# A change to a kernel

A Trainium2 kernel in Tile for eight cores. Each change is traced through the code before it is run; then its result is given, and at the end why.

## The inputs

From the reference program:

~~~python
D_MODEL = 1024
BATCH = 1
SEQ = 2048
DEPTH = 1
CHUNK = 64
D_MIX = D_MODEL
D_ATT = D_MIX // 2
N_ATT_HEADS = 8
ATT_HEAD_DIM = D_ATT // N_ATT_HEADS
LEFT_CHUNKS = 8
BAND = (LEFT_CHUNKS + 1) * CHUNK
REL_CLIP = 128
D_GLA_V = D_MIX - D_ATT
N_GLA_HEADS = 4
D_GLA_K = D_GLA_V // 2
GLA_HEAD_K = D_GLA_K // N_GLA_HEADS
GLA_HEAD_V = D_GLA_V // N_GLA_HEADS
GLA_LOW_RANK = 16
GLA_TAU = 16.0
D_PLE = 256
LN_EPS = 1e-5
RMS_EPS = 1e-6
DEEPNORM_ALPHA = (2.0 * DEPTH) ** 0.25
DEEPNORM_BETA = (8.0 * DEPTH) ** -0.25
D_IN_PROJ = 4 * D_ATT + 2 * D_GLA_K + 2 * D_GLA_V + GLA_LOW_RANK
kernel_name = "hymba_chunked_attn_gla_deepnorm"
_first_inputs = setup_float32
_narrow_inputs = setup_float32
~~~

The reference program's inputs, by name, type and shape, before any split over the cores:

~~~text
x: bfloat16 [1, 2048, 1024]
p: bfloat16 [1, 1, 2048, 256]
ln_in_g: bfloat16 [1024]
ln_in_b: bfloat16 [1024]
w_in: bfloat16 [1, 1024, 3600]
w_gla_gate: bfloat16 [1, 16, 256]
b_gla_gate: bfloat16 [1, 256]
rel_bias: bfloat16 [1, 8, 257]
gla_norm_g: bfloat16 [1, 4, 128]
w_out: bfloat16 [1, 1024, 1024]
w_ple: bfloat16 [1, 256, 1024]
w_ple_gate: bfloat16 [1, 1024, 1024]
b_ple_gate: bfloat16 [1, 1024]
ln_g: bfloat16 [1, 1024]
ln_b: bfloat16 [1, 1024]
~~~

## The kernel

This version passes the check below. Parts that the changes do not touch are left out, as marked.

~~~python
import ml_dtypes
import numpy as np
import concourse.bass as bass
import concourse.tile as tile
from concourse import mybir
from concourse.libnrt import (
    PhysicalAddress,
    get_dma_mask_from_physical,
    logical_to_physical_core_id,
)
BF = mybir.dt.bfloat16
F32 = mybir.dt.float32
AF = mybir.ActivationFunctionType
ALU = mybir.AluOpType
ET = mybir.EngineType
GROUPS = [list(range(8))]
ALPHA = 2.0 ** 0.25
# ... lines 18 to 20 left out
    rows = ("core_a", "core_b", "hbm")
# ... lines 22 to 50 left out
def kernel(tc: tile.TileContext, ins: dict, outs: list) -> None:
    nc = tc.nc
    out = outs[0].rearrange("b (r t p) d -> b r t p d", r=8, t=2, p=128)[0]
    V, A, G, T, SP = nc.vector, nc.scalar, nc.gpsimd, nc.tensor, nc.sync
    ident_d = nc.inline_tensor(np.eye(128).astype(bf16), "c_ident")
    flip_d = nc.inline_tensor(np.eye(128)[::-1].astype(bf16), "c_flip")
    mask_d = nc.inline_tensor(_mask_table(), "c_mask")
    s_i = np.arange(128)[:, None] % 64
    t_i = np.arange(128)[None, :] % 64
    tri_d = nc.inline_tensor((t_i >= s_i).astype(np.int32), "c_tri")
    before = np.repeat((np.arange(8)[None, :] < np.arange(8)[:, None]).astype(np.float32)[:, None, :], 128, axis=1)
    before_d = nc.inline_tensor(before, "c_before")
    w_in = ins["w_in"].rearrange("b (k p) c -> b p k c", p=128)[0]
    w_out_d = ins["w_out"].rearrange("b (k p) c -> b p k c", p=128)[0]
    w_g_d = ins["w_ple_gate"].rearrange("b (k p) c -> b p k c", p=128)[0]
    w_p_d = ins["w_ple"].rearrange("b (k p) c -> b p k c", p=128)[0]
    with (
# ... lines 68 to 71 left out
        tc.tile_pool(name="dr", bufs=1, space=bass.MemoryType.DRAM) as dr,
    ):
        def big():
            return ps.tile([128, 1024], F32, name="big")
        def mm():
            return ps.tile([128, 512], F32, name="mm")
        def ptile():
            return ps.tile([128, 1024], BF, name="pt")
        sp_pid = SP.partition_id()
        PE_ONLY = {ET.PE}
        x_sb = cst.tile([128, 2, 1024], BF, name="x_sb")
        xr = ins["x"].rearrange("b (t p) d -> b p t d", p=128)[0]
        p_sb = cst.tile([128, 2, 256], BF, name="p_sb")
        ident = cst.tile([128, 128], BF, name="ident")
        flip = cst.tile([128, 128], BF, name="flip")
        rel_sb = cst.tile([8, 257], BF, name="rel_sb")
# ... lines 88 to 103 stand in the diff
            for i in range(parts):
                SP.dma_start(
                    out=w[:, i * step:(i + 1) * step, :],
                    in_=src[:, i * step:(i + 1) * step, c0:c0 + n],
                )
            return w
        wA = cst.tile([128, 8192], BF, name="wA")
# ... lines 111 to 179 stand in the diff
                T.matmul(dst, lhsT=w[:, k, c0:c0 + 128], rhs=hT[:, k, :], start=(k == 0), stop=(k == 7))
        def proj_row(dst, w, t, n=512):
            for k in range(8):
                T.matmul(dst, lhsT=hT[:, k, t * 128:(t + 1) * 128], rhs=w[:, k, 0:n], start=(k == 0), stop=(k == 7))
        def v_rows(t):
            m = mm()
            proj_row(m[:], w_av, t)
            V.tensor_copy(
                kv[:, 2, 1024 + t * 520:1024 + (t + 1) * 520].rearrange("p (h e) -> p h e", e=65)[:, :, 0:64],
# ... lines 189 to 233 stand in the diff
                    for i in range(2):
# ... lines 235 to 240 stand in the diff
                dsts = [ph[(me + 1) % 8], ph[(me + 2) % 8]]
                tr = []
                for d, m_, b in zip(dsts, _halo_engines(ph[me], dsts), (1, 0)):
                    pa = PhysicalAddress.from_phys(d)
                    tr.append(bass.RemoteDMATransfer(
                        dma_engine_mask=m_, srcs=[kv[:, 2, :]],
                        dsts=[bass.Dst(kv[:, b, :], rid=pa.rid, pnc=pa.pnc, write_sem=sem_kv.sem)],
                    ))
                cc.remote_dma_fused(tr)
                inc = 0
                for back in (1, 2):
                    s = (me - back) % 8
# ... lines 253 to 258 stand in the diff
            glr = cst.tile([128, 256], BF, name="glr")
            az = cst.tile([128, 512], F32, name="az")
            zm = cst.tile([128, 512], F32, name="zm")
# ... lines 262 to 265 left out
            st = cst.tile([128, 258], F32, name="st")
            Dc = cst.tile([128, 2, 4], F32, name="Dc")
            kc = cst.tile([128, 2, 256], BF, name="kc")
            ka = cst.tile([128, 2, 256], BF, name="ka")
            kd = cst.tile([128, 2, 256], BF, name="kd")
            gv = cst.tile([128, 2, 512], BF, name="gv")
            aq = cst.tile([128, 4, 256], BF, name="aq")
            sga = cst.tile([128, 2, 512], BF, name="sga")
            gsg = cst.tile([128, 2, 512], BF, name="gsg")
            kdr = cst.tile([128, 2, 2, 128], BF, name="kdr")
            mix = [cst.tile([128, 1024], BF, name=f"mix{t}") for t in range(2)]
            def gates(t, w, dst):
                m = mm()
                proj_row(m[:], w, t)
                th = wk.tile([128, 512], BF, name="th")
                A.activation(th[:], m[:], AF.Tanh, scale=0.5)
                V.scalar_tensor_tensor(dst, th[:], 1.0, m[:], op0=ALU.add, op1=ALU.mult)
            man = tc.manual_schedule(engines=PE_ONLY)
            man.__enter__()
# ... lines 285 to 293 stand in the diff
            for c in range(2):
                sl = slice(c * 256, (c + 1) * 256)
                A.activation(az[:, sl], m[:, sl], AF.Abs, bias=bgla[:, c:c + 1])
                V.tensor_scalar(zm[:, sl], m[:, sl], bgla[:, c:c + 1], 0.0, op0=ALU.add, op1=ALU.min)
            A.activation(az[:], az[:], AF.Exp, scale=-1.0)
            A.activation(az[:], az[:], AF.Ln, bias=1.0)
# ... lines 300 to 311 left out
            for c in range(4):
                G.tensor_tensor(Pc[:, :, c + 1], Pc[:, :, c], Le[:, :, c], op=ALU.add)
            for a in range(2):
                G.tensor_tensor(
                    Lin[:, a * 256:(a + 1) * 256].rearrange("p (c t) -> p c t", t=64),
                    L[:, a * 256:(a + 1) * 256].rearrange("p (c t) -> p c t", t=64),
# ... lines 318 to 418 stand in the diff
                    a, hh = h // 2, h % 2
                    oh = o[:, h * 128:(h + 1) * 128]
                    T.matmul(oh, lhsT=att[:, 2 * t + a, hh, :], rhs=gv[:, t, h * 128:(h + 1) * 128], start=True, stop=False)
                    for par in range(2):
                        c = 2 * t + par
                        if c:
                            T.matmul(
                                o[par * 64:par * 64 + 64, h * 128:(h + 1) * 128],
                                lhsT=qf[:, a, hh, c * 64:(c + 1) * 64], rhs=Sb[c][:, a * 128:(a + 1) * 128],
                                start=False, stop=False)
                    T.matmul(oh, lhsT=qi[:, a, hh, t * 128:(t + 1) * 128], rhs=Sinb[:, a * 128:(a + 1) * 128], start=False, stop=True)
                ss = wk.tile([128, 4], F32, name="ss")
                for h in range(4):
                    junk = wk.tile([128, 128], BF, name="junk")
                    A.activation(junk[:], o[:, h * 128:(h + 1) * 128], AF.Square, accum_out=ss[:, h:h + 1])
                k2 = (2 * ALPHA) ** 2
                G.tensor_scalar(ss[:], ss[:], k2 / 128, 1e-6 * k2, op0=ALU.mult, op1=ALU.add)
                rs = wk.tile([128, 4], F32, name="rs")
                G.tensor_tensor(rs[:], ss[:], mhalf[:], op=ALU.pow)
                for h in range(4):
                    V.scalar_tensor_tensor(
                        mix[t][:, 512 + h * 128:512 + (h + 1) * 128], o[:, h * 128:(h + 1) * 128], rs[:, h:h + 1],
# ... lines 441 to 447 stand in the diff
                c0 = hp * 256
                for hh in range(2):
                    pr = slice(hh * 64, hh * 64 + 64)
                    lhs = aq[pr, hp, t * 128:(t + 1) * 128]
                    T.matmul(ss[hh][:, 0:512].rearrange("p (b u) -> p b u", b=2), lhsT=lhs, rhs=kv[pr, t:t + 2, c0:c0 + 256], start=True, stop=False)
                for hh in range(2):
                    pr = slice(hh * 64, hh * 64 + 64)
# ... lines 455 to 465 left out
            def att_softmax(i):
                t, hp = pairs[i]
                pbs = []
                for hh in range(2):
# ... lines 470 to 473 left out
                    A.activation(pb[:], sn[:], AF.Exp, scale=-1.0, bias=nm[:])
                    pbs.append(pb)
                live[i] = pbs
            def att_values(i):
                t, hp = pairs[i]
                kts = [0, 1, 2, 3, 4] if t == 0 else [2, 3, 4, 5, 1]
# ... lines 480 to 485 stand in the diff
                    for j in range(5):
                        T.transpose(pt[:, j * 128:(j + 1) * 128], live[i][hh][:, j * 128:(j + 1) * 128], ident[:])
                    pT = wk.tile([128, 5, 128], BF, name="pT")
                    pf = pT[:].rearrange("p j q -> p (j q)")
                    if hh == 0:
                        V.tensor_copy(pf, pt[:, 0:640])
# ... lines 492 to 561 stand in the diff
                mv = wk.tile([128, 2], F32, name="mv")
                V.bn_aggr(mv[:], st6[:, 0:parts, :])
                eps1 = wk.tile([128, 1], F32, name="eps1")
                V.tensor_scalar(eps1[:], mv[:, 1:2], 1e-5, None, op0=ALU.add)
                rstd = wk.tile([128, 1], F32, name="rstd")
                if t == 0:
                    G.tensor_tensor(rstd[:], eps1[:], mhalf[:, 0:1], op=ALU.pow)
                else:
# ... lines 570 to 646 stand in the diff
~~~

## The check

Each version is built for the chip and then run in the instruction-level simulator with its race detector on. The run must end, and the outputs must be finite and agree with the reference within bounds. A version can fail by a data race, a semaphore race, a deadlock, NaN or inf, wrong values, a read of memory that it has not written, or a refusal by the build. The simulator fills memory that was never written with NaN and refuses most reads of bytes that still belong to an earlier tile. Tile gives a tile its slot at its first write; tiles of one tag take their slots in the order in which the code first writes them, while other ready work may be reordered; a deadlock over slots is found when the kernel is built.

## Change 1, to the kernel above

~~~diff
--- before.py
+++ after.py
@@ -88,16 +88,19 @@
         SP.dma_start(out=x_sb[:, 0, :], in_=xr[:, 0, :])
         A.dma_start(out=x_sb[:, 1, :], in_=xr[:, 1, :])
         A.dma_start(out=ident[:], in_=ident_d[:, :])
-        A.dma_start(out=p_sb[:], in_=ins["p"].rearrange("a b (t p) d -> a b p t d", p=128)[0, 0])
-        A.dma_start(out=rel_sb[:], in_=ins["rel_bias"][0])
+        mhalf = cst.tile([128, 4], F32, name="mhalf")
         lng_b = cst.tile([128, 8], BF, name="lng_b")
         lnb_b = cst.tile([128, 8], BF, name="lnb_b")
+        lng = cst.tile([128, 8], F32, name="lng")
+        lnb = cst.tile([128, 8], F32, name="lnb")
+        wgate = cst.tile([128, 256], BF, name="wgate")
+        bgla_b = cst.tile([128, 2], BF, name="bgla_b")
+        bgla = cst.tile([128, 2], F32, name="bgla")
+        G.memset(mhalf[:], -0.5)
         G.dma_start(out=lng_b[:], in_=ins["ln_in_g"].rearrange("(k p) -> p k", p=128))
         G.dma_start(out=lnb_b[:], in_=ins["ln_in_b"].rearrange("(k p) -> p k", p=128))
-        lng = cst.tile([128, 8], F32, name="lng")
-        lnb = cst.tile([128, 8], F32, name="lnb")
-        G.tensor_copy(lng[:], lng_b[:])
-        G.tensor_copy(lnb[:], lnb_b[:])
+        A.activation(lng[:], lng_b[:], AF.Copy)
+        A.activation(lnb[:], lnb_b[:], AF.Copy)
         def wload(name, src, c0, n, k=8, parts=2, view=None):
             w = view if view is not None else cst.tile([128, k, n], BF, name=name)
             step = k // parts
@@ -111,69 +114,36 @@
         wB = cst.tile([128, 8192], BF, name="wB")
         def half(w, i):
             return w[:, i * 4096:(i + 1) * 4096].rearrange("p (k c) -> p k c", k=8)
-        w_pl = wload("w_pl", w_p_d, 0, 1024, k=2, parts=1)
         w_av = wload("", w_in, 1024, 512, view=half(wA, 1))
         w_ak = wload("", w_in, 512, 512, view=half(wA, 0))
-        wgate = cst.tile([128, 256], BF, name="wgate")
-        G.memset(wgate[:], 0.0)
-        G.dma_start(out=wgate[112:128, :], in_=ins["w_gla_gate"][0])
-        bgla_b = cst.tile([128, 2], BF, name="bgla_b")
-        G.dma_start(out=bgla_b[:], in_=ins["b_gla_gate"].rearrange("b (k p) -> b p k", p=128)[0])
-        bgla = cst.tile([128, 2], F32, name="bgla")
-        G.tensor_copy(bgla[:], bgla_b[:])
-        A.dma_start(out=flip[:], in_=flip_d[:, :])
-        tri = cst.tile([128, 128], mybir.dt.int32, name="tri")
-        A.dma_start(out=tri[:], in_=tri_d[:, :])
-        rev = cst.tile([8, 384], BF, name="rev")
-        far = cst.tile([8, 1], F32, name="far")
-        G.tensor_copy(far[:], rel_sb[:, 256:257])
-        G.tensor_scalar(rev[:, 128:384], rel_sb[:, 255::-1], far[:], None, op0=ALU.subtract)
-        G.memset(rev[:, 0:128], 0.0)
-        rev_d = dr.tile([8, 384], BF, name="rev_d")
-        A.dma_start(out=rev_d[:], in_=rev[:])
-        toe = cst.tile([128, 8, 256], BF, name="toe")
-        rv = rev_d[:]
-        A.dma_start(out=toe[:], in_=bass.AP(rv.tensor, rv.offset, [[1, 128], [384, 8], [1, 256]]))
         w_gg = wload("w_gg", w_in, 3072, 528)
         w_gqk = wload("", w_in, 2048, 512, view=half(wB, 0))
         w_gv = wload("", w_in, 2560, 512, view=half(wB, 1))
         w_aq = wload("w_aq", w_in, 0, 512)
-        w_ag = wload("w_ag", w_in, 1536, 512)
+        tri = cst.tile([128, 128], mybir.dt.int32, name="tri")
+        rev = cst.tile([8, 384], BF, name="rev")
+        far = cst.tile([8, 1], F32, name="far")
+        rev_d = dr.tile([8, 384], BF, name="rev_d")
+        toe = cst.tile([128, 8, 256], BF, name="toe")
+        brow = cst.tile([128, 1024], BF, name="brow")
+        e0 = cst.tile([128, 128], BF, name="e0")
+        scanm = cst.tile([128, 512], BF, name="scanm")
         maskt = cst.tile([128, 2, 640], BF, name="maskt")
-        SP.dma_start(
-            out=maskt[:],
-            in_=mask_d[bass.ds(sp_pid, 1), :, :].rearrange("a p (t u) -> (a p) t u", t=2),
-        )
         beforet = cst.tile([128, 8], F32, name="beforet")
-        SP.dma_start(out=beforet[:], in_=before_d[bass.ds(sp_pid, 1), :, :].rearrange("a p j -> (a p) j"))
         gn_bc = cst.tile([128, 512], BF, name="gn_bc")
         lg_bc = cst.tile([128, 1024], BF, name="lg_bc")
         lb_bc = cst.tile([128, 1024], BF, name="lb_bc")
-        brow = cst.tile([128, 1024], BF, name="brow")
-        SP.dma_start(out=gn_bc[:], in_=ins["gla_norm_g"].rearrange("b h d -> b (h d)").to_broadcast([128, 512]))
-        G.memset(brow[:], 0.0)
-        SP.dma_start(out=brow[0:1, :], in_=ins["b_ple_gate"][:, :])
-        e0 = cst.tile([128, 128], BF, name="e0")
-        G.memset(e0[:], 0.0)
-        G.memset(e0[0:1, :], 1.0)
-        mhalf = cst.tile([128, 4], F32, name="mhalf")
-        G.memset(mhalf[:], -0.5)
-        scanm = cst.tile([128, 512], BF, name="scanm")
-        G.memset(scanm[:], 1.0)
-        G.memset(scanm[:].rearrange("p (c t) -> p c t", t=64)[:, :, 0:1], 0.0)
         kv = cst.tile([128, 3, 2064], BF, name="kv")
-        G.memset(kv[:, 2, 1024:2064].rearrange("p (n e) -> p n e", e=65)[:, :, 64:65], 1.0)
-        recv = dr.tile([2, 8, 128, 1024], BF, name="recv")
+        recv0 = dr.tile([128, 8, 1024], BF, name="recv0")
+        recv1 = cst.tile([128, 8, 1024], BF, name="recv1")
         every = cst.tile([128, 8, 258], F32, name="every")
         qf = cst.tile([128, 2, 2, 256], BF, name="qf")
         qa = cst.tile([128, 2, 2, 256], BF, name="qa")
         qi = cst.tile([128, 2, 2, 256], BF, name="qi")
         att = cst.tile([128, 4, 2, 128], BF, name="att")
-        for z in (qf, qa, qi, att):
-            G.memset(z[:], 0.0)
         xh = cst.tile([128, 2, 1024], BF, name="xh")
         hT = cst.tile([128, 8, 256], BF, name="hT")
-        ple = cst.tile([128, 2, 1024], BF, name="ple")
+        ple = xh
         pTT = cst.tile([128, 2, 256], BF, name="pTT")
         def proj_ch(dst, w, c0):
             for k in range(8):
@@ -189,45 +159,49 @@
                 m[:].rearrange("p (h e) -> p h e", e=64),
             )
         with tc.collective(
-            replica_groups=GROUPS, shared_outs=[kv[:], every[:], recv[:]], sems=4
+            replica_groups=GROUPS, shared_outs=[kv[:], every[:], recv0[:], recv1[:]], sems=5
         ) as cc:
-            sem_kv, sem_st, sem_o0, sem_o1 = cc.sems
-            for t in range(2):
-                st6 = wk.tile([128, 2, 6], F32, name="st6")
-                for i in range(2):
-                    V.bn_stats(st6[:, i, :], x_sb[:, t, i * 512:(i + 1) * 512])
-                mv = wk.tile([128, 2], F32, name="mv")
-                V.bn_aggr(mv[:], st6[:])
-                eps1 = wk.tile([128, 1], F32, name="eps1")
-                V.tensor_scalar(eps1[:], mv[:, 1:2], 1e-5, None, op0=ALU.add)
-                sd = wk.tile([128, 1], F32, name="sd")
-                A.activation(sd[:], eps1[:], AF.Sqrt)
-                rstd = wk.tile([128, 1], F32, name="rstd")
-                V.reciprocal(rstd[:], sd[:])
-                V.tensor_scalar(xh[:, t, :], x_sb[:, t, :], mv[:, 0:1], rstd[:], op0=ALU.subtract, op1=ALU.mult)
-            with tc.manual_schedule(engines=PE_ONLY):
-                pt = ptile()
-                ptv = pt[:, 0:512].rearrange("p (k r) -> p k r", k=2)
-                for k in range(2):
-                    for t in range(2):
-                        T.transpose(ptv[:, k, t * 128:(t + 1) * 128], p_sb[:, t, k * 128:(k + 1) * 128], ident[:])
-                A.activation(pTT[:].rearrange("p k r -> p (k r)"), pt[:, 0:512], AF.Copy, scale=0.5)
+            sem_kv, sem_st, sem_o0, sem_o1, sem_o2 = cc.sems
+            with tc.manual_schedule(engines={ET.PE, ET.DVE, ET.Pool}):
+                G.memset(wgate[:], 0.0)
+                G.dma_start(out=rel_sb[:], in_=ins["rel_bias"][0])
+                G.dma_start(out=bgla_b[:], in_=ins["b_gla_gate"].rearrange("b (k p) -> b p k", p=128)[0])
+                mvs, rstds = [], []
                 for t in range(2):
-                    for n in range(2):
-                        m = mm()
-                        for k in range(2):
-                            T.matmul(m[:], lhsT=pTT[:, k, t * 128:(t + 1) * 128], rhs=w_pl[:, k, n * 512:(n + 1) * 512], start=(k == 0), stop=(k == 1))
-                        A.activation(ple[:, t, n * 512:(n + 1) * 512], m[:], AF.Copy)
-                for t in range(2):
-                    pt = ptile()
-                    for k in range(8):
-                        T.transpose(pt[:, k * 128:(k + 1) * 128], xh[:, t, k * 128:(k + 1) * 128], ident[:])
-                    for k in range(8):
-                        dst, src = hT[:, k, t * 128:(t + 1) * 128], pt[:, k * 128:(k + 1) * 128]
-                        if k % 2:
-                            A.activation(dst, src, AF.Identity, bias=lnb[:, k:k + 1], scale=lng[:, k:k + 1])
-                        else:
-                            V.tensor_scalar(dst, src, lng[:, k:k + 1], lnb[:, k:k + 1], op0=ALU.mult, op1=ALU.add)
+                    st6 = wk.tile([128, 2, 6], F32, name="st6")
+                    for i in range(2):
+                        V.bn_stats(st6[:, i, :], x_sb[:, t, i * 512:(i + 1) * 512])
+                    mv = wk.tile([128, 2], F32, name="mv")
+                    V.bn_aggr(mv[:], st6[:])
+                    eps1 = wk.tile([128, 1], F32, name="eps1")
+                    V.tensor_scalar(eps1[:], mv[:, 1:2], 1e-5, None, op0=ALU.add)
+                    rstd = wk.tile([128, 1], F32, name="rstd")
+                    G.tensor_tensor(rstd[:], eps1[:], mhalf[:, 0:1], op=ALU.pow)
+                    mvs.append(mv)
+                    rstds.append(rstd)
+                G.dma_start(out=wgate[112:128, :], in_=ins["w_gla_gate"][0])
+                G.memset(kv[:, 2, 1024:2064].rearrange("p (n e) -> p n e", e=65)[:, :, 64:65], 1.0)
+                def xh_t(t):
+                    V.tensor_scalar(xh[:, t, :], x_sb[:, t, :], mvs[t][:, 0:1], rstds[t][:], op0=ALU.subtract, op1=ALU.mult)
+                def ln_evac(t, k):
+                    dst, src = hT[:, k, t * 128:(t + 1) * 128], pts[t][:, k * 128:(k + 1) * 128]
+                    if k % 2:
+                        A.activation(dst, src, AF.Identity, bias=lnb[:, k:k + 1], scale=lng[:, k:k + 1])
+                    else:
+                        V.tensor_scalar(dst, src, lng[:, k:k + 1], lnb[:, k:k + 1], op0=ALU.mult, op1=ALU.add)
+                pts = [ptile(), ptile()]
+                xh_t(0)
+                for k in range(8):
+                    T.transpose(pts[0][:, k * 128:(k + 1) * 128], xh[:, 0, k * 128:(k + 1) * 128], ident[:])
+                for k in range(4):
+                    ln_evac(0, k)
+                xh_t(1)
+                for k in range(4, 8):
+                    ln_evac(0, k)
+                for k in range(8):
+                    T.transpose(pts[1][:, k * 128:(k + 1) * 128], xh[:, 1, k * 128:(k + 1) * 128], ident[:])
+                for k in range(8):
+                    ln_evac(1, k)
                 v_rows(0)
                 for j in range(2):
                     m = mm()
@@ -235,6 +209,26 @@
                         proj_ch(m[:, i * 256:(i + 1) * 256], w_ak, (2 * j + i) * 128)
                     A.activation(kv[:, 2, j * 512:(j + 1) * 512], m[:], AF.Copy)
                 v_rows(1)
+            G.tensor_copy(bgla[:], bgla_b[:])
+            G.tensor_copy(far[:], rel_sb[:, 256:257])
+            G.tensor_scalar(rev[:, 128:384], rel_sb[:, 255::-1], far[:], None, op0=ALU.subtract)
+            G.memset(rev[:, 0:128], 0.0)
+            G.memset(scanm[:], 1.0)
+            G.memset(scanm[:].rearrange("p (c t) -> p c t", t=64)[:, :, 0:1], 0.0)
+            SP.dma_start(out=rev_d[:], in_=rev[:])
+            rv = rev_d[:]
+            SP.dma_start(out=toe[:], in_=bass.AP(rv.tensor, rv.offset, [[1, 128], [384, 8], [1, 256]]))
+            SP.dma_start(out=flip[:], in_=flip_d[:, :])
+            SP.dma_start(
+                out=maskt[:],
+                in_=mask_d[bass.ds(sp_pid, 1), :, :].rearrange("a p (t u) -> (a p) t u", t=2),
+            )
+            w_ag = wload("w_ag", w_in, 1536, 512)
+            SP.dma_start(out=tri[:], in_=tri_d[:, :])
+            SP.dma_start(out=gn_bc[:], in_=ins["gla_norm_g"].rearrange("b h d -> b (h d)").to_broadcast([128, 512]))
+            SP.dma_start(out=p_sb[:], in_=ins["p"].rearrange("a b (t p) d -> a b p t d", p=128)[0, 0])
+            w_pl = wload("w_pl", w_p_d, 0, 1024, k=2, parts=1)
+            SP.dma_start(out=beforet[:], in_=before_d[bass.ds(sp_pid, 1), :, :].rearrange("a p j -> (a p) j"))
             for arm in tc.SwitchCoreId([ET.Pool], n=256):
                 ph = _phys(arm)
                 me = arm.logical % 8
@@ -253,6 +247,12 @@
                     to = [ph[(s + 1) % 8], ph[(s + 2) % 8]]
                     inc += _halo_engines(ph[s], to)[back - 1].bit_count()
                 cc.wait_inc(sem_kv, inc, acquire=[kv[:, 0:2, :]])
+            for z in (qf, qa, qi, att):
+                G.memset(z[:], 0.0)
+            G.memset(brow[:], 0.0)
+            G.memset(e0[:], 0.0)
+            G.memset(e0[0:1, :], 1.0)
+            SP.dma_start(out=brow[0:1, :], in_=ins["b_ple_gate"][:, :])
             SP.dma_start(out=lg_bc[:], in_=ins["ln_g"][:, :].to_broadcast([128, 1024]))
             SP.dma_start(out=lb_bc[:], in_=ins["ln_b"][:, :].to_broadcast([128, 1024]))
             w_ou = wload("", w_out_d, 0, 1024, view=wA[:].rearrange("p (k c) -> p k c", k=8))
@@ -285,9 +285,12 @@
             m = mm()
             proj_ch(m[:, 0:256], w_gg, 400)
             A.activation(glr[:], m[:, 0:256], AF.Copy)
-            mkq = big()
+            gk32 = cst.tile([128, 512], F32, name="gk32")
+            gq32 = cst.tile([128, 512], F32, name="gq32")
+            m = mm()
             for c in range(2):
-                proj_ch(mkq[:, c * 256:(c + 1) * 256], w_gqk, 256 + c * 128)
+                proj_ch(m[:, c * 256:(c + 1) * 256], w_gqk, 256 + c * 128)
+            A.activation(gk32[:], m[:], AF.Copy)
             m = mm()
             for c in range(2):
                 T.matmul(m[:, c * 256:(c + 1) * 256], lhsT=wgate[:, c * 128:(c + 1) * 128], rhs=glr[:], start=True, stop=True)
@@ -318,101 +321,116 @@
                     Pc[:, a, 0:4].unsqueeze(2).to_broadcast([128, 4, 64]), op=ALU.add)
             A.activation(st[:, 256:258], Pc[:, :, 4], AF.Exp, scale=1 / 16)
             A.activation(ein[:], Lin[:], AF.Exp, scale=1 / 16)
+            m = mm()
+            for c in range(2):
+                proj_ch(m[:, c * 256:(c + 1) * 256], w_gqk, c * 128)
+            A.activation(gq32[:], m[:], AF.Copy, scale=0.125)
             for t in range(2):
                 m = mm()
                 proj_row(m[:], w_gv, t)
                 A.activation(gv[:, t, :], m[:], AF.Copy)
-            for c in range(2):
-                proj_ch(mkq[:, 512 + c * 256:512 + (c + 1) * 256], w_gqk, c * 128)
             w_pg = wload("", w_g_d, 0, 1024, view=wB[:].rearrange("p (k c) -> p k c", k=8))
             for j in range(2):
                 m = mm()
                 for i in range(2):
                     proj_ch(m[:, i * 256:(i + 1) * 256], w_aq, (2 * j + i) * 128)
                 A.activation(aq[:, 2 * j:2 * j + 2, :].rearrange("p a r -> p (a r)"), m[:], AF.Copy, scale=0.125)
-            V.tensor_tensor(kd[:].rearrange("p a r -> p (a r)"), mkq[:, 0:512], ekd[:], op=ALU.mult)
-            V.tensor_tensor(kc[:].rearrange("p a r -> p (a r)"), mkq[:, 0:512], enL[:], op=ALU.mult)
-            V.tensor_tensor(ka[:].rearrange("p a r -> p (a r)"), mkq[:, 0:512], eL[:], op=ALU.mult)
-            for z, e in ((qf, eL), (qa, enL), (qi, ein)):
+            V.tensor_tensor(kd[:].rearrange("p a r -> p (a r)"), gk32[:], ekd[:], op=ALU.mult)
+            V.tensor_tensor(kc[:].rearrange("p a r -> p (a r)"), gk32[:], enL[:], op=ALU.mult)
+            V.tensor_tensor(ka[:].rearrange("p a r -> p (a r)"), gk32[:], eL[:], op=ALU.mult)
+            for z, e, eng in ((qf, eL, V), (qa, enL, G), (qi, ein, G)):
                 for hh in range(2):
                     pr = slice(hh * 64, hh * 64 + 64)
-                    V.scalar_tensor_tensor(
-                        z[pr, :, hh, :], mkq[pr, 512:1024].rearrange("p (a r) -> p a r", a=2), 0.125,
-                        e[pr, :].rearrange("p (a r) -> p a r", a=2),
-                        op0=ALU.mult, op1=ALU.mult)
-            gates(0, w_ag, sga[:, 0, :])
-            gates(1, w_ag, sga[:, 1, :])
-            pt = ptile()
-            for t in range(2):
-                for a in range(2):
-                    T.transpose(pt[:, (t * 2 + a) * 128:(t * 2 + a + 1) * 128], kd[:, a, t * 128:(t + 1) * 128], ident[:])
-            V.tensor_copy(kdr[:].rearrange("p t a c -> p (t a c)"), pt[:, 0:512])
-            sg = wk.tile([128, 512], BF, name="sg")
-            gates(0, w_gg, sg[:])
-            G.tensor_tensor(gsg[:, 0, :], sg[:], gn_bc[:], op=ALU.mult)
-            mst = big()
-            for c in range(4):
-                t, par = c // 2, c % 2
-                rows = slice(par * 64, par * 64 + 64)
-                for a in range(2):
-                    for hh in range(2):
-                        T.matmul(
-                            mst[hh * 64:hh * 64 + 64, par * 512 + t * 256 + a * 128:par * 512 + t * 256 + (a + 1) * 128],
-                            lhsT=kdr[rows, t, a, hh * 64:(hh + 1) * 64],
-                            rhs=gv[rows, t, (2 * a + hh) * 128:(2 * a + hh + 1) * 128], start=True, stop=True)
+                    eng.tensor_tensor(
+                        z[pr, :, hh, :], gq32[pr, :].rearrange("p (a r) -> p a r", a=2),
+                        e[pr, :].rearrange("p (a r) -> p a r", a=2), op=ALU.mult)
+            def gate_gg(t):
+                sg = wk.tile([128, 512], BF, name="sg")
+                gates(t, w_gg, sg[:])
+                G.tensor_tensor(gsg[:, t, :], sg[:], gn_bc[:], op=ALU.mult)
+            def kd_T():
+                pt = ptile()
+                for t in range(2):
+                    for a in range(2):
+                        T.transpose(pt[:, (t * 2 + a) * 128:(t * 2 + a + 1) * 128], kd[:, a, t * 128:(t + 1) * 128], ident[:])
+                V.tensor_copy(kdr[:].rearrange("p t a c -> p (t a c)"), pt[:, 0:512])
             Sf = [None]
             Sb = [None]
-            for c in range(4):
-                off = (c % 2) * 512 + (c // 2) * 256
-                nf = st if c == 3 else cst.tile([128, 256], F32, name=f"Sf{c}")
-                if c == 0:
-                    V.tensor_copy(nf[:], mst[:, off:off + 256])
-                else:
+            def states():
+                mst = [mm(), mm()]
+                for c in range(4):
+                    t, par = c // 2, c % 2
+                    rows = slice(par * 64, par * 64 + 64)
                     for a in range(2):
-                        sl = slice(a * 128, (a + 1) * 128)
-                        V.scalar_tensor_tensor(
-                            nf[:, sl], Sf[c][:, sl], Dc[:, a, c:c + 1], mst[:, off + a * 128:off + (a + 1) * 128],
-                            op0=ALU.mult, op1=ALU.add)
-                Sf.append(nf)
-                if c < 3:
-                    nb = cst.tile([128, 256], BF, name=f"Sb{c}")
-                    G.tensor_copy(nb[:], nf[:])
-                    Sb.append(nb)
-            inc = cc.remote_dma_broadcast_einops(every[:], st[:], remote_sem=sem_st, repeat="R p f -> S p R f")
-            cc.wait_inc(sem_st, inc, acquire=[every[:]])
-            sg = wk.tile([128, 512], BF, name="sg")
-            gates(1, w_gg, sg[:])
-            G.tensor_tensor(gsg[:, 1, :], sg[:], gn_bc[:], op=ALU.mult)
-            sc = big()
-            sv = sc[:].rearrange("p (c f h t) -> p c f h t", c=4, f=2, h=2)
-            for t in range(2):
+                        for hh in range(2):
+                            T.matmul(
+                                mst[par][hh * 64:hh * 64 + 64, t * 256 + a * 128:t * 256 + (a + 1) * 128],
+                                lhsT=kdr[rows, t, a, hh * 64:(hh + 1) * 64],
+                                rhs=gv[rows, t, (2 * a + hh) * 128:(2 * a + hh + 1) * 128], start=True, stop=True)
+                for c in range(4):
+                    t, par = c // 2, c % 2
+                    nf = st if c == 3 else cst.tile([128, 256], F32, name=f"Sf{c}")
+                    if c == 0:
+                        V.tensor_copy(nf[:], mst[0][:, 0:256])
+                    else:
+                        for a in range(2):
+                            sl = slice(a * 128, (a + 1) * 128)
+                            V.scalar_tensor_tensor(
+                                nf[:, sl], Sf[c][:, sl], Dc[:, a, c:c + 1],
+                                mst[par][:, t * 256 + a * 128:t * 256 + (a + 1) * 128],
+                                op0=ALU.mult, op1=ALU.add)
+                    Sf.append(nf)
+                    if c < 3:
+                        nb = cst.tile([128, 256], BF, name=f"Sb{c}")
+                        G.tensor_copy(nb[:], nf[:])
+                        Sb.append(nb)
+                inc = cc.remote_dma_broadcast_einops(every[:], st[:], remote_sem=sem_st, repeat="R p f -> S p R f")
+                cc.wait_inc(sem_st, inc, acquire=[every[:]])
+            def gla_scores(t):
+                sc = mm()
+                sv = sc[:].rearrange("p (c f h t) -> p c f h t", c=2, f=2, h=2)
                 for a in range(2):
                     for par in range(2):
                         rr = slice(t * 128 + par * 64, t * 128 + par * 64 + 64)
                         pr = slice(par * 64, par * 64 + 64)
-                        T.matmul(sv[pr, 2 * t + a, 0], lhsT=kc[:, a, rr], rhs=qf[:, a, :, rr], start=True, stop=True)
-                        T.matmul(sv[pr, 2 * t + a, 1], lhsT=ka[:, a, rr], rhs=qa[:, a, :, rr], start=True, stop=True)
-            for par in range(2):
-                pr = slice(par * 64, par * 64 + 64)
-                dst = att[pr, :, :, par * 64:par * 64 + 64]
-                A.activation(dst, sv[pr, :, 1], AF.Copy)
-                for c in range(4):
-                    V.copy_predicated(att[pr, c, :, par * 64:par * 64 + 64], tri[pr, :].rearrange("p (h t) -> p h t", h=2), sv[pr, c, 0])
-            dm = cst.tile([128, 8, 2], F32, name="dm")
-            em = every
-            bj = beforet[:].unsqueeze(2)
-            G.tensor_scalar(dm[:], every[:, :, 256:258], 1.0, None, op0=ALU.subtract)
-            G.tensor_tensor(dm[:], dm[:], bj.to_broadcast([128, 8, 2]), op=ALU.mult)
-            G.tensor_scalar(dm[:], dm[:], 1.0, None, op0=ALU.add)
-            G.tensor_tensor(em[:, :, 0:256], every[:, :, 0:256], bj.to_broadcast([128, 8, 256]), op=ALU.mult)
-            Sin = cst.tile([128, 256], F32, name="Sin")
+                        T.matmul(sv[pr, a, 0], lhsT=kc[:, a, rr], rhs=qf[:, a, :, rr], start=True, stop=True)
+                        T.matmul(sv[pr, a, 1], lhsT=ka[:, a, rr], rhs=qa[:, a, :, rr], start=True, stop=True)
+                for par in range(2):
+                    pr = slice(par * 64, par * 64 + 64)
+                    A.activation(att[pr, 2 * t:2 * t + 2, :, par * 64:par * 64 + 64], sv[pr, :, 1], AF.Copy)
+                    for a in range(2):
+                        V.copy_predicated(
+                            att[pr, 2 * t + a, :, par * 64:par * 64 + 64],
+                            tri[pr, :].rearrange("p (h t) -> p h t", h=2), sv[pr, a, 0])
+            def ple_rows():
+                pt = ptile()
+                ptv = pt[:, 0:512].rearrange("p (k r) -> p k r", k=2)
+                for k in range(2):
+                    for t in range(2):
+                        T.transpose(ptv[:, k, t * 128:(t + 1) * 128], p_sb[:, t, k * 128:(k + 1) * 128], ident[:])
+                A.activation(pTT[:].rearrange("p k r -> p (k r)"), pt[:, 0:512], AF.Copy, scale=0.5)
+                for t in range(2):
+                    for n in range(2):
+                        m = mm()
+                        for k in range(2):
+                            T.matmul(m[:], lhsT=pTT[:, k, t * 128:(t + 1) * 128], rhs=w_pl[:, k, n * 512:(n + 1) * 512], start=(k == 0), stop=(k == 1))
+                        A.activation(ple[:, t, n * 512:(n + 1) * 512], m[:], AF.Copy)
             Sinb = cst.tile([128, 256], BF, name="Sinb")
-            V.tensor_copy(Sin[:], em[:, 0, 0:256])
-            for j in range(1, 7):
-                for a in range(2):
-                    sl = slice(a * 128, (a + 1) * 128)
-                    dst = Sinb if j == 6 else Sin
-                    V.scalar_tensor_tensor(dst[:, sl], Sin[:, sl], dm[:, j, a:a + 1], em[:, j, sl], op0=ALU.mult, op1=ALU.add)
+            def state_in():
+                dm = cst.tile([128, 8, 2], F32, name="dm")
+                em = every
+                bj = beforet[:].unsqueeze(2)
+                G.tensor_scalar(dm[:], every[:, :, 256:258], 1.0, None, op0=ALU.subtract)
+                G.tensor_tensor(dm[:], dm[:], bj.to_broadcast([128, 8, 2]), op=ALU.mult)
+                G.tensor_scalar(dm[:], dm[:], 1.0, None, op0=ALU.add)
+                G.tensor_tensor(em[:, :, 0:256], every[:, :, 0:256], bj.to_broadcast([128, 8, 256]), op=ALU.mult)
+                Sin = cst.tile([128, 256], F32, name="Sin")
+                V.tensor_copy(Sin[:], em[:, 0, 0:256])
+                for j in range(1, 7):
+                    for a in range(2):
+                        sl = slice(a * 128, (a + 1) * 128)
+                        dst = Sinb if j == 6 else Sin
+                        V.scalar_tensor_tensor(dst[:, sl], Sin[:, sl], dm[:, j, a:a + 1], em[:, j, sl], op0=ALU.mult, op1=ALU.add)
             def gla_out(t):
                 o = mm()
                 for h in range(4):
@@ -441,7 +459,8 @@
                         gsg[:, t, h * 128:(h + 1) * 128], op0=ALU.mult, op1=ALU.mult)
             pairs = [(t, hp) for t in range(2) for hp in range(4)]
             live = {}
-            mixT = [fin.tile([128, 8, 128], BF, name=f"mixT{t}") for t in range(2)]
+            ggf = w_gg[:].rearrange("p k c -> p (k c)")
+            mixT = [ggf[:, t * 1024:(t + 1) * 1024].rearrange("p (k r) -> p k r", k=8) for t in range(2)]
             def att_scores(i):
                 t, hp = pairs[i]
                 ss = [big(), big()]
@@ -480,6 +499,22 @@
                 if hp % 2 == 0:
                     live["O"] = mm()
                 Ov = live["O"][:, 0:260].rearrange("p (h e) -> p h e", e=65)
+                for hh in range(2):
+                    h = 2 * hp + hh
+                    for j, kt in enumerate(kts):
+                        vb = 1024 + (kt % 2) * 520 + h * 65
+                        T.matmul(Ov[:, h % 4, :], lhsT=live[i][hh][:, j, :], rhs=kv[:, kt // 2, vb:vb + 65], start=(j == 0), stop=(j == 4))
+                if hp % 2 == 1:
+                    g = hp // 2
+                    ri = wk.tile([128, 4], F32, name="ri")
+                    V.reciprocal(ri[:], Ov[:, :, 64])
+                    V.tensor_scalar(ri[:], ri[:], 0.5 / ALPHA, None, op0=ALU.mult)
+                    on = wk.tile([128, 4, 64], BF, name="on")
+                    V.tensor_tensor(on[:], Ov[:, :, 0:64], ri[:].unsqueeze(2).to_broadcast([128, 4, 64]), op=ALU.mult)
+                    V.tensor_tensor(
+                        mix[t][:, g * 256:(g + 1) * 256], on[:].rearrange("p h e -> p (h e)"),
+                        sga[:, t, g * 256:(g + 1) * 256], op=ALU.mult)
+            def att_T(i):
                 pTs = []
                 for hh in range(2):
                     pt = ptile()
@@ -492,70 +527,61 @@
                     else:
                         A.activation(pf, pt[:, 0:640], AF.Copy)
                     pTs.append(pT)
-                for hh in range(2):
-                    h = 2 * hp + hh
-                    for j, kt in enumerate(kts):
-                        vb = 1024 + (kt % 2) * 520 + h * 65
-                        T.matmul(Ov[:, h % 4, :], lhsT=pTs[hh][:, j, :], rhs=kv[:, kt // 2, vb:vb + 65], start=(j == 0), stop=(j == 4))
-                if hp % 2 == 1:
-                    g = hp // 2
-                    ri = wk.tile([128, 4], F32, name="ri")
-                    V.reciprocal(ri[:], Ov[:, :, 64])
-                    V.tensor_scalar(ri[:], ri[:], 0.5 / ALPHA, None, op0=ALU.mult)
-                    for hl in range(4):
-                        h = 4 * g + hl
-                        V.scalar_tensor_tensor(
-                            mix[t][:, h * 64:(h + 1) * 64], Ov[:, hl, 0:64], ri[:, hl:hl + 1],
-                            sga[:, t, h * 64:(h + 1) * 64], op0=ALU.mult, op1=ALU.mult)
+                live[i] = pTs
             def mix_T(t, k0, k1):
                 pt = ptile()
                 for k in range(k0, k1):
                     T.transpose(pt[:, k * 128:(k + 1) * 128], mix[t][:, k * 128:(k + 1) * 128], ident[:])
                 A.activation(mixT[t][:, k0:k1, :].rearrange("p k r -> p (k r)"), pt[:, k0 * 128:k1 * 128], AF.Copy)
             def out_h(t, dst, n):
-                for k in range(4):
-                    kk = n * 4 + k
-                    T.matmul(dst[:, k * 128:(k + 1) * 128], lhsT=hT[:, kk, t * 128:(t + 1) * 128], rhs=ident[:], start=(k == 0), stop=False)
+                for j in range(4):
+                    T.matmul(dst[:, j * 128:(j + 1) * 128], lhsT=ident[:], rhs=hT[:, 4 * n + j, t * 128:(t + 1) * 128], start=(j == 0), stop=False)
             def out_k(t, dst, n, ks, last=False):
-                for k in ks:
-                    T.matmul(dst, lhsT=mixT[t][:, k, :], rhs=w_ou[:, k, n * 512:(n + 1) * 512], start=False, stop=(last and k == ks[-1]))
-            r = [fin.tile([128, 1024], BF, name=f"r{t}") for t in range(2)]
-            rp = [fin.tile([128, 1024], BF, name=f"rp{t}") for t in range(2)]
-            rT = [fin.tile([128, 8, 128], BF, name="rT") for t in range(2)]
-            def r_half(t, src, n):
-                sl = slice(n * 512, (n + 1) * 512)
-                if n == 0:
-                    A.activation(r[t][:, sl], src, AF.Copy, scale=ALPHA)
+                for j in range(4):
+                    c0 = (4 * n + j) * 128
+                    for k in ks:
+                        T.matmul(dst[:, j * 128:(j + 1) * 128], lhsT=w_ou[:, k, c0:c0 + 128], rhs=mixT[t][:, k, :], start=False, stop=(last and k == ks[-1] and j == 3))
+            rp = [x_sb[:, t, :] for t in range(2)]
+            aqf = w_aq[:].rearrange("p k c -> p (k c)")
+            rT = [aqf[:, t * 1024:(t + 1) * 1024].rearrange("p (k r) -> p k r", k=8) for t in range(2)]
+            ybt = [aqf[:, 2048 + t * 1024:3072 + t * 1024] for t in range(2)]
+            def rT_half(t, src, n):
+                dst = rT[t][:, 4 * n:4 * n + 4, :].rearrange("p k r -> p (k r)")
+                if n == 0 or t == 0:
+                    A.activation(dst, src, AF.Copy, scale=ALPHA)
                 else:
-                    V.tensor_scalar(r[t][:, sl], src, ALPHA, None, op0=ALU.mult)
-                G.tensor_tensor(rp[t][:, sl], r[t][:, sl], ple[:, t, sl], op=ALU.add)
-            def r_T(t):
+                    V.tensor_scalar(dst, src, ALPHA, None, op0=ALU.mult)
+            def r_rows(t):
                 pt = ptile()
-                for n in range(2):
-                    for k in range(4 * n, 4 * n + 4):
-                        T.transpose(pt[:, k * 128:(k + 1) * 128], r[t][:, k * 128:(k + 1) * 128], ident[:])
-                    dst = rT[t][:, 4 * n:4 * n + 4, :].rearrange("p k r -> p (k r)")
-                    src = pt[:, n * 512:(n + 1) * 512]
-                    if n == 0:
-                        A.activation(dst, src, AF.Copy)
-                    else:
-                        V.tensor_copy(dst, src)
+                for k in range(8):
+                    T.transpose(pt[:, k * 128:(k + 1) * 128], rT[t][:, k, :], ident[:])
+                if t == 0:
+                    r = ggf[:, 2048:3072]
+                    A.activation(r, pt[:], AF.Copy)
+                    G.tensor_tensor(rp[t], r, ple[:, t, :], op=ALU.add)
+                else:
+                    V.tensor_tensor(rp[t], pt[:], ple[:, t, :], op=ALU.add)
             tail = {}
             def gate(t, dst, c0, n):
+                gate_mm(t, dst, c0, n)
+                gate_post(t, dst, c0, n)
+            def gate_mm(t, dst, c0, n):
                 sl = slice(c0, c0 + n)
                 if c0 == 0:
                     tail[t] = (
-                        fin.tile([128, 1024], BF, name="thz"),
+                        ggf[:, 3072:4096],
                         fin.tile([128, 1024], F32, name="r2"),
                         wk.tile([128, 4, 6], F32, name="st24"),
                     )
-                th, r2, st6 = tail[t]
                 T.matmul(dst, lhsT=e0[:], rhs=brow[:, sl], start=True, stop=False)
                 for k in range(8):
                     T.matmul(dst, lhsT=rT[t][:, k, :], rhs=w_pg[:, k, sl], start=False, stop=(k == 7))
+            def gate_post(t, dst, c0, n):
+                sl = slice(c0, c0 + n)
+                th, r2, st6 = tail[t]
                 A.activation(th[:, sl], dst, AF.Tanh, scale=0.5)
                 V.tensor_tensor(th[:, sl], th[:, sl], ple[:, t, sl], op=ALU.mult)
-                V.tensor_tensor(r2[:, sl], th[:, sl], rp[t][:, sl], op=ALU.add)
+                (G if t == 0 else V).tensor_tensor(r2[:, sl], th[:, sl], rp[t][:, sl], op=ALU.add)
                 V.bn_stats(st6[:, c0 // n, :], r2[:, sl])
             def norm(t, parts):
                 th, r2, st6 = tail[t]
@@ -570,77 +596,91 @@
                     sd = wk.tile([128, 1], F32, name="sd")
                     A.activation(sd[:], eps1[:], AF.Sqrt)
                     V.reciprocal(rstd[:], sd[:])
-                yb = wk.tile([128, 1024], BF, name="yb")
+                yb = ybt[t]
+                E = G if t == 0 else V
+                if t == 1:
+                    nmr = wk.tile([128, 1], F32, name="nmr")
+                    V.scalar_tensor_tensor(nmr[:], mv[:, 0:1], -1.0, rstd[:], op0=ALU.mult, op1=ALU.mult)
                 for n in range(2):
                     sl = slice(n * 512, (n + 1) * 512)
-                    V.tensor_scalar(th[:, sl], r2[:, sl], mv[:, 0:1], rstd[:], op0=ALU.subtract, op1=ALU.mult)
-                    V.tensor_tensor(th[:, sl], th[:, sl], lg_bc[:, sl], op=ALU.mult)
-                    V.tensor_tensor(yb[:, sl], th[:, sl], lb_bc[:, sl], op=ALU.add)
+                    if t == 1 and n == 1:
+                        A.activation(th[:, sl], r2[:, sl], AF.Identity, bias=nmr[:], scale=rstd[:])
+                    else:
+                        V.tensor_scalar(th[:, sl], r2[:, sl], mv[:, 0:1], rstd[:], op0=ALU.subtract, op1=ALU.mult)
+                    E.tensor_tensor(th[:, sl], th[:, sl], lg_bc[:, sl], op=ALU.mult)
+                    E.tensor_tensor(yb[:, sl], th[:, sl], lb_bc[:, sl], op=ALU.add)
                 return yb
-            def send(t, yb):
-                sem = (sem_o0, sem_o1)[t]
+            def send(t, yb, parts):
+                w = 1024 // len(parts)
+                recv = (recv0, recv1)[t]
                 for arm in tc.SwitchCoreId([ET.Pool, ET.SP], n=256):
                     ph = _phys(arm)
                     me = arm.logical % 8
                     if me:
                         mask = get_dma_mask_from_physical(ph[me], ph[0])
                         pa = PhysicalAddress.from_phys(ph[0])
-                        cc.remote_dma_fused([bass.RemoteDMATransfer(
-                            dma_engine_mask=mask, srcs=[yb[:]],
-                            dsts=[bass.Dst(recv[t, me], rid=pa.rid, pnc=pa.pnc, write_sem=sem.sem)],
-                        )])
+                        for c, sem in enumerate(parts):
+                            sl = slice(c * w, (c + 1) * w)
+                            cc.remote_dma_fused([bass.RemoteDMATransfer(
+                                dma_engine_mask=mask, srcs=[yb[:, sl]],
+                                dsts=[bass.Dst(recv[:, me, sl], rid=pa.rid, pnc=pa.pnc, write_sem=sem.sem)],
+                            )])
                     else:
                         inc = sum(get_dma_mask_from_physical(ph[s], ph[0]).bit_count() for s in range(1, 8))
-                        SP.dma_start(out=out[0, t], in_=yb[:])
-                        cc.wait_inc(sem, inc, acquire=[recv[t]])
-                        for s in range(1, 8):
-                            SP.dma_start(out=out[s, t], in_=recv[t, s])
+                        SP.dma_start(out=out[0, t], in_=yb)
+                        for c, sem in enumerate(parts):
+                            sl = slice(c * w, (c + 1) * w)
+                            cc.wait_inc(sem, inc, acquire=[recv[:, :, sl]])
+                            SP.dma_start(out=out[1:8, t, :, sl].rearrange("r p d -> p r d"), in_=recv[:, 1:8, sl])
+            def out_rows(t):
+                for n in range(2):
+                    R = mm()
+                    out_h(t, R, n)
+                    out_k(t, R, n, list(range(4, 8)) + list(range(4)), last=True)
+                    rT_half(t, R[:], n)
+            def gate_half(t, n):
+                Z = mm()
+                gate(t, Z[:], n * 512, 512)
+            ys = {}
+            def out_early():
+                ys["R"] = big()
+                for n in range(2):
+                    sl = slice(n * 512, (n + 1) * 512)
+                    out_h(1, ys["R"][:, sl], n)
+                    out_k(1, ys["R"][:, sl], n, [4, 5, 6, 7, 0, 1])
+            fill = {
+                0: [kd_T, lambda: gates(0, w_ag, sga[:, 0, :]), states],
+                1: [lambda: gate_gg(0)],
+                2: [lambda: gla_scores(0), lambda: gla_scores(1), lambda: gates(1, w_ag, sga[:, 1, :])],
+                3: [lambda: gate_gg(1), ple_rows, state_in],
+                4: [lambda: gla_out(0), lambda: gla_out(1), lambda: mix_T(0, 4, 8), lambda: mix_T(0, 0, 4)],
+                5: [lambda: out_rows(0), lambda: mix_T(1, 4, 8)],
+                6: [lambda: r_rows(0), lambda: gate_half(0, 0), lambda: mix_T(1, 0, 2)],
+                7: [lambda: gate_half(0, 1), out_early],
+            }
             att_scores(0)
             for i in range(8):
                 att_softmax(i)
                 if i < 7:
                     att_scores(i + 1)
-                if i == 1:
-                    gla_out(0)
-                elif i == 2:
-                    gla_out(1)
-                    mix_T(0, 4, 8)
-                elif i == 3:
-                    mix_T(1, 4, 8)
-                elif i == 4:
-                    mix_T(0, 0, 4)
-                    for n in range(2):
-                        R = mm()
-                        out_h(0, R, n)
-                        out_k(0, R[:], n, list(range(4, 8)) + list(range(4)), last=True)
-                        r_half(0, R[:], n)
-                elif i == 5:
-                    r_T(0)
-                    Z = mm()
-                    gate(0, Z[:], 0, 512)
-                elif i == 6:
-                    Z = mm()
-                    gate(0, Z[:], 512, 512)
-                    yb0 = norm(0, 2)
-                    mix_T(1, 0, 2)
-                elif i == 7:
-                    R1 = big()
-                    for n in range(2):
-                        sl = slice(n * 512, (n + 1) * 512)
-                        out_h(1, R1[:, sl], n)
-                        out_k(1, R1[:, sl], n, [4, 5, 6, 7, 0, 1])
+                att_T(i)
+                for f in fill[i]:
+                    f()
                 att_values(i)
+            yb0 = norm(0, 2)
             man.__exit__(None, None, None)
-            send(0, yb0)
+            send(0, yb0, [sem_o0])
             with tc.manual_schedule(engines=PE_ONLY):
                 mix_T(1, 2, 4)
                 for n in range(2):
                     sl = slice(n * 512, (n + 1) * 512)
-                    out_k(1, R1[:, sl], n, [2, 3], last=True)
-                    r_half(1, R1[:, sl], n)
-                r_T(1)
+                    out_k(1, ys["R"][:, sl], n, [2, 3], last=True)
+                    rT_half(1, ys["R"][:, sl], n)
                 Z = big()
                 for c in range(4):
-                    gate(1, Z[:, c * 256:(c + 1) * 256], c * 256, 256)
+                    gate_mm(1, Z[:, c * 256:(c + 1) * 256], c * 256, 256)
+                    if c == 0:
+                        r_rows(1)
+                    gate_post(1, Z[:, c * 256:(c + 1) * 256], c * 256, 256)
                 yb1 = norm(1, 4)
-            send(1, yb1)
+            send(1, yb1, [sem_o1, sem_o2])
~~~

### Trace

1. The diff, hunk by hunk.
   - Loads and constants: `mhalf`, `lng`, `wgate` and `bgla` are declared earlier. `lng` and `lnb` are converted on ScalarE.
   - Tables: `recv` splits into `recv0` (DRAM) and `recv1` (SBUF, [128, 8, 1024] bf16). `ple = xh`.
   - Collective: `sems=5`. Layer norm runs under a manual schedule of PE, DVE and Pool, with two live `pts`.
   - After the key/value projections: `rev`, `toe`, `flip`, `maskt`, `w_ag`, `p_sb` and `w_pl` loads move to SP. Zeroing of `qf, qa, qi, att` moves after the kv exchange.
   - GLA: `mkq` becomes `gk32` and `gq32`. `mst` becomes two `mm` tiles. Scores use one `mm` per `t`. Blocks become functions called from `fill`.
   - Attention: `att_T` is split from `att_values`, and `on` is added.
   - Output: the projection is transposed, with `mixT`, `r`, `th`, `rp`, `rT` and `ybt` as views of `w_gg`, `x_sb` and `w_aq`.
   - Send: split over `sem_o1` and `sem_o2` for `t=1`.

2. Layer norm in fixed order. DVE order: statistics for t=0, then t=1, then `xh_t(0)`, which reads `mvs[0]` and `rstds[0]`. Does the tag `mv` hold two? The width of `wk` is left out, but the earlier `att_values` made both `pT` tiles of one pair ("pTs.append(pT)") before any value matmul, so `wk` likely has at least two slots. Pool makes `rstd` from `eps1` and `mhalf`; `G.memset(mhalf[:], -0.5)` precedes it. Nothing before `xh_t(0)` on DVE depends on PE, so no cycle forms. PE transposes `pts[0]`, and evacuations 0 to 3 free nothing that `xh_t(1)` needs. `pts[1]` is first written after all evacuations of `pts[0]` are listed, so even one `pt` slot would suffice.

3. Moved first writes. `wgate`: memset, then rows 112 to 127 by DMA, read only at the gate matmul. `rel_sb`, `bgla_b`: loaded before the copies into `far` and `bgla`. `rev` columns 0:128 and 128:384 are both written before `rev_d`. The `toe` pattern's last element is 127 + 7*384 + 255 = 3070, inside 3072. `kv` column 64 of each head is memset before the send of `kv[:, 2, :]`, and the range 1024 + 1040 = 2064 is exact. `e0` and `brow` are zeroed, and row 0 filled, before the gate reads them. The zeroing of `qf`, `qa`, `qi` and `att` still precedes the `eng.tensor_tensor` writes of half the rows. No read comes before its writer.

4. `gk32`, `gq32`. Each [128, 512] fp32 copy fills both 256-column halves. `gq32` carries the 0.125 formerly in the scalar_tensor_tensor. GpSimd now takes the `qa` and `qi` products: could an operand be in PSUM, which the Trainium skill's PSUM page forbids for GpSimd? `gq32` is in `cst`, and `e` is a table that GLA keeps beside it; `gq32[pr]` and `e[pr]` start in the same partition, 0 or 64.

5. PSUM slots for `mm`. The earlier code held `live["O"]` over pair 4 to 5 while `Z = mm()` was taken, so at least two slots exist. Pair 0: `states` takes two `mm`; `O` is first written afterwards in `att_values(0)`. Pair 1: `O` held, `gate_gg(0)` uses one. Pair 2: `O` was released by `att_values(1)`. Pair 3: `O` held, `gate_gg(1)` and `ple_rows` take one at a time. Pair 5: `O` plus `R`. Pair 7: `O` plus `Z`; `out_early` takes a `big` once scores 7 are consumed, with no scores 8. The tail's `Z = big()` is the second. Two of each are enough throughout.

6. Row tiles in `states`. Contraction rows are 0:64 for even c and 64:128 for odd c. The skill's PSUM page says different row tiles must not write one bank at once. `mst[par]` gives each row half its own bank; inside one bank only `hh` column tiles differ. Scores: "p (c f h t)" is 2*2*2*64 = 512, exactly one bank, and every matmul starts and stops alone.

7. Transposed projection. `lhsT=ident, rhs=hT[...]` puts channel by row in the bank; `lhsT=w_ou[:, k, c0:c0+128], rhs=mixT[t][:, k, :]` gives the same orientation. For n=0, j=0 sets start and clears the whole bank's bits, as the skill's PSUM page states; j=1..3 then overwrite cleared columns, and the later products add. In `out_early` each n has its own bank. `stop` falls only on j=3: do columns 0:384 remain unusable? The skill states that last_mm has no observable effect on hardware. `rT` gets ALPHA times the sum, `r_rows` transposes it back, and the values match the old `r`.

8. Reused storage. `w_gg` has 8*528 = 4224 elements; views end at 4096. Its last weight read is `gate_gg(1)` at i=3, and `mixT` is first written at i=4. `r` at 2048:3072 is written at i=6. `th` at 3072:4096 is shared by both t: `norm(0)` finishes in code order before `gate_mm(1, ...)`, so the WAR is seen on one tile. `w_aq` (4096) was last read when `aq` was made, before `rT`. `x_sb` was last read by `xh_t`. `ple` overwrites `xh` at i=3, long after its transposes.

9. Order of fills. `gates(0)` at i=0 precedes `att_values(1)`, which reads `sga[:, 0]`. `state_in` at 3 precedes `gla_out` at 4. `mix_T(0, 0, 4)` at 4 follows `att_values(3)`; `mix_T(1, 0, 2)` at 6 follows `att_values(5)`; columns 256:512 of t=1 wait for after the loop. `out_early` uses k 4 to 7, 0, 1 only. `live[i]` is replaced by `pTs` before `att_values(i)` reads it as `[:, j, :]`. Every producer is listed first.

10. Waits across cores. Each core sends kv before waiting for it, and sends `st` in pair 0 with no need of another core's `st`. No ring of waits follows.

11. Sends. Seven senders raise `sem_o1` for columns 0:512 and `sem_o2` for 512:1024, each by the bits of one mask; core 0 expects the sum of those masks on each. Could a second-half increment satisfy the first wait? Separate semaphores rule that out. Output [1:8] permuted to [128, 7, w] matches `recv[:, 1:8, sl]`. `recv1` is in `shared_outs`, as `every` is, and has no other local user, so an early arrival hits nothing.

12. Space. Added: `recv1` 16 KiB, `gk32` and `gq32` 4 KiB, and `on` 0.5 KiB a slot. Removed: `ple` 4 KiB, `yb` 2 KiB a slot, and `mixT`, `r`, `rp`, `rT`, `thz`, eight tags of 2 KiB times the width of `fin`. With one `fin` slot and two `wk` slots, 21 KiB are added and 24 KiB removed, so the total shrinks.

13. Weighing. No fault was met. The riskiest access is the shared `th` and the `mixT` views inside `w_gg`; `gate_gg(1)` in `fill[3]` before `mix_T(0, 4, 8)` in `fill[4]` closes it. Residual doubt lies in the left-out pool widths and the SBUF target of the remote write. A pass is the forecast.

Verdict before the run: it passes the check (chance of passing: 77 in 100).

### Result

The version passed the check.

## Why change 1 passed

A near version deadlocked:

~~~text
concourse.bass_interp.DeadlockException: Deadlock detected!
Tile mm_1110 (needed by I-1115, InstMatmult from kernel.py::366) is waiting for a slot of tag 'mm' (without tag= or offset=, a tile's tag is its name) of pool 'ps' (bufs=2); all of that tag's slots are held by mm_1062, mm_1109.
If the tiles on a line above must be live at the same time, raise bufs= for their tag or give some of them another tag.
Core 0, ins I-1116, InstMatmult from kernel.py::366 deadlocked waiting for instruction I-1115, InstMatmult from kernel.py::366 to start in instruction I-1116
[cut]
~~~

From that version to this one:

~~~diff
--- before.py
+++ after.py
@@ -650,6 +650,6 @@
                     out_k(1, ys["R"][:, sl], n, [4, 5, 6, 7, 0, 1])
             fill = {
-                0: [lambda: gates(0, w_ag, sga[:, 0, :]), kd_T],
-                1: [states, lambda: gate_gg(0)],
+                0: [kd_T, lambda: gates(0, w_ag, sga[:, 0, :]), states],
+                1: [lambda: gate_gg(0)],
                 2: [lambda: gla_scores(0), lambda: gla_scores(1), lambda: gates(1, w_ag, sga[:, 1, :])],
                 3: [lambda: gate_gg(1), ple_rows, state_in],
~~~

The tightest place is the `mm` tag, which the message gives as `bufs=2`. `states` opens `mst = [mm(), mm()]` and needs both at once. c=0 and c=2 write `mst[0]`, c=1 and c=3 write `mst[1]`, and on the PE the c=2 matmuls come after those of c=1, so `mst[0]` cannot retire before `mst[1]` is written. Nothing else of that tag may be live then.

The passing table keeps this true with `states` in `fill[0]`. It runs before `att_values(0)` first writes `live["O"] = mm()`, and the earlier `gates(0, ...)` tile is read out without needing `states`.

The near version puts `states` in `fill[1]`. By then `att_values(0)` has opened `live["O"]`, which is held until `att_values(1)`, a call placed after `fill[1]`. The message fits: `mm_1109` and `mm_1110` are numbered in a row, as `mst = [mm(), mm()]` makes them, and the four numbers before I-1115 leave room for the four matmuls of c=0, so I-1115 is the first write of `mst[1]`, and `mm_1062`, made earlier, is `O`. PE order is fixed by the manual schedule, so the matmuls of `att_values(1)`, which must run before `O` can be released, stand behind the blocked one.

That a tile takes its slot at its first write is stated under the check; that it waits while the slots of its tag are held is shown by the message; the order comes from the code. The near version yields no program.

The trace in hindsight. Step 5 decided it: "`states` takes two `mm`; `O` is first written afterwards in `att_values(0)`". This is exactly the order that the near version breaks. Its inference of at least two slots is confirmed by `bufs=2`.

No step that the verdict rests on is false. Step 1 is wrong in one detail: the loads of `maskt`, `w_ag` and `w_pl` do not move to SP, which issued them before too; they only move later in the code.

Step 13 named the `th` and `mixT` views as the riskiest access, while the near run shows that the `mm` slots were the tighter place; step 5 had already closed it. Steps 2 and 12 rested on the left-out widths of `wk` and `fin`, and step 5 on the left-out width of `big`. The pass settles that these pools suffice in the build and that the simulator accepts the write into `recv1` in SBUF. The same on a chip is not run.

To carry over. When work is moved between the trips of a loop under a manual PE order, count the tiles of each PSUM tag live at the new place, including an accumulator opened in one trip and released in the next, against `bufs`.
